# A change to a kernel

A Trainium2 kernel in Tile. Each change is traced through the code before it is run; then its result is given, and at the end why.

## The inputs

From the reference program:

~~~python
D_MODEL = 1024
BATCH = 1
SEQ = 256
DEPTH = 2
CTX_LEN = 256
GRID_W = 64
NORM_EPS = 1e-6
LRU_WIDTH = D_MODEL
LRU_BLOCKS = 16
LRU_BLOCK_W = LRU_WIDTH // LRU_BLOCKS
CONV_WIDTH = 4
RGLRU_C = 8.0
GLA_HEADS = 4
GLA_DK = D_MODEL // 2 // GLA_HEADS
GLA_DV = D_MODEL // GLA_HEADS
GLA_GATE_RANK = 16
GLA_TAU = 16.0
GLA_CHUNK = 64
ATT_HEADS = 8
ATT_KV_HEADS = 2
ATT_GROUP = ATT_HEADS // ATT_KV_HEADS
HEAD_DIM = 128
Q_BLOCK = 128
ROPE_THETA = 10000.0
ROPE_AXIS_DIM = HEAD_DIM // 2
D_FF = 4 * D_MODEL
N_BRANCHES = 3
BRANCH_WIDTH = D_MODEL
PROJ_WIDTHS = (LRU_WIDTH, LRU_WIDTH,
               GLA_HEADS * GLA_DK, GLA_HEADS * GLA_DK, GLA_HEADS * GLA_DV, GLA_HEADS * GLA_DV, 2 * GLA_GATE_RANK,
               ATT_HEADS * HEAD_DIM, ATT_KV_HEADS * HEAD_DIM, ATT_KV_HEADS * HEAD_DIM,
               N_BRANCHES * D_MODEL)
PROJ_SPLITS = tuple(sum(PROJ_WIDTHS[:i + 1]) for i in range(len(PROJ_WIDTHS) - 1))
D_PROJ = sum(PROJ_WIDTHS)
~~~

The reference program's inputs, by name, type and shape:

~~~text
x: float32 [1, 256, 1024]
c: float32 [1, 1024]
ctx: float32 [1, 256, 1024]
c_ctx: float32 [1024]
mod_w: float32 [2, 1024, 6144]
mod_b: float32 [2, 6144]
norm1_g: float32 [2, 1024]
norm2_g: float32 [2, 1024]
w_in: float32 [2, 1024, 9760]
conv_w: float32 [2, 4, 1024]
conv_b: float32 [2, 1024]
lru_a_w: float32 [2, 2, 16, 64, 64]
lru_a_b: float32 [2, 2, 1024]
lru_x_w: float32 [2, 2, 16, 64, 64]
lru_x_b: float32 [2, 2, 1024]
lru_lambda: float32 [2, 2, 1024]
gla_gate_w: float32 [2, 2, 16, 512]
gla_gate_b: float32 [2, 2, 512]
gla_norm_g: float32 [2, 256]
q_norm_g: float32 [2, 128]
k_norm_g: float32 [2, 128]
w_branch: float32 [2, 3, 1024, 1024]
w_out: float32 [2, 1024, 1024]
mlp_w1: float32 [2, 1024, 4096]
mlp_w2: float32 [2, 4096, 1024]
~~~

## The kernel

This version passes the check below.

~~~python
from contextlib import ExitStack
import concourse.bass as bass
import concourse.tile as tile
from concourse import mybir
from concourse._compat import with_exitstack
F32 = mybir.dt.float32
F32R = mybir.dt.float32r
U32 = mybir.dt.uint32
AF = mybir.ActivationFunctionType
ALU = mybir.AluOpType
PSUM = bass.MemoryType.PSUM
D = 1024
KT = 8
T = 512
EPS = 1e-6
NT2, NT1 = 13, 15
LYS0, LYS1 = (3, 2, 2, 1, 0), (3, 2, 2, 1, 0)
MG = (0, 0, 4, 8, 8), (0, 0, 4, 8, 8)
QORD = "q0mmfq1mmmfummm", "q0mmfq1mmmmmmf"
WSPB, EBB, WRB = 3, 1, 3
NSPL = 5
WQ = 1
E_KC, E_QC, E_O, E_NEW, E_DEC, E_K, E_V, E_KT, E_PT = "V", "S", "S", "S", "G", "S", "S", "V", "V"
E_LYH, E_LXH, E_LXL = "S", "S", "V"
PMM = 4
NHP = 800
GZP, G0P = 2, 6
AHEAD = 800
L_SM, L_PT = 4.0, 1.5
M_A, M_S = 300, 2.0
NDVE = (0, 2, 5)
NL = 2
O_LX, O_LY, O_GQ, O_GK, O_GV, O_GR, O_GZ = 0, 1024, 2048, 2560, 3072, 4096, 5120
O_AQ, O_AK, O_AV, O_BG = 5152, 6176, 6432, 6688
PCOLS = {}
_n = 0
for _name, _w in (("n1", 8), ("n2", 8), ("modb", 48), ("cw", 32), ("cb", 8), ("ab", 16), ("xb", 16),
                  ("lam", 16), ("gb", 8), ("gng", 2), ("qg", 1), ("kg", 1)):
    PCOLS[_name] = (_n, _n + _w)
    _n += _w
NPAR = _n
def weight_order(l):
    o = []
    o += [("in", O_LY + 128 * i) for i in range(8)]
    o += [("in", O_LX + 128 * i) for i in range(8)]
    def head(h):
        return ([("in", O_GK + 128 * h), ("in", O_GQ + 128 * h)]
                + [("tok", O_GV + 256 * h, j) for j in range(4) if h % 2 == 0]
                + [("in", O_GR + 256 * h), ("in", O_GR + 256 * h + 128)])
    def merge(b, i):
        return [("br", b, i), ("in", O_BG + 1024 * b + 128 * i)]
    for h in range(2):
        o += head(h)
    for i in range(4):
        o += merge(0, i)
    o += head(2)
    for i in range(4, 8):
        o += merge(0, i)
    o += head(3)
    for c in (O_AK, O_AQ, O_AQ + 512):
        o += [("tok", c, j) for j in range(4)]
    for b in (1, 2):
        for i in range(8):
            o += merge(b, i)
    o += [("out", i) for i in range(8)]
    for c in range(5):
        if c < 4:
            o += [("w1", 8 * c + i) for i in range(8)]
        if c > 0:
            o += [("w2", c - 1, i) for i in range(8)]
    return o
class Tokens:
    def __init__(self, t, first):
        self.t, self.first = t, first
    def __getitem__(self, key):
        p, k, s = key
        return self.t[p, k, s.start - self.first:(T if s.stop is None else s.stop) - self.first]
@with_exitstack
def trunk_kernel(ctx: ExitStack, tc: tile.TileContext, out: bass.AP, d: dict):
    nc = tc.nc
    V, S, G, P = nc.vector, nc.scalar, nc.gpsimd, nc.tensor
    const = ctx.enter_context(tc.tile_pool(name="const", bufs=1))
    wraw = ctx.enter_context(tc.tile_pool(name="wraw", bufs=WRB))
    wsp = ctx.enter_context(tc.tile_pool(name="wsp", bufs=WSPB))
    hp = ctx.enter_context(tc.tile_pool(name="hp", bufs=1))
    yp = ctx.enter_context(tc.tile_pool(name="yp", bufs=2))
    bigp = ctx.enter_context(tc.tile_pool(name="bigp", bufs=1))
    lp = ctx.enter_context(tc.tile_pool(name="lp", bufs=1))
    t2 = ctx.enter_context(tc.tile_pool(name="t2", bufs=NT2))
    t1 = ctx.enter_context(tc.tile_pool(name="t1", bufs=NT1))
    sm = ctx.enter_context(tc.tile_pool(name="sm", bufs=2))
    ps_mm = ctx.enter_context(tc.tile_pool(name="ps_mm", bufs=PMM, space=PSUM))
    ps_mx = ctx.enter_context(tc.tile_pool(name="ps_mx", bufs=8 - PMM, space=PSUM))
    def tmp():
        return t2.tile([128, 512], F32, name="t2")
    def tmp1(dt=F32, shape=(128, 256)):
        return t1.tile(list(shape), dt, name="t1")
    def rsqrt(dst, src, scale, eps):
        n = src.shape[-1]
        V.tensor_scalar(dst, src, scale, eps, op0=ALU.mult, op1=ALU.add)
        G.tensor_tensor(dst, dst, mhalf[:, :n], op=ALU.pow)
    def cp(e):
        return {"V": V.tensor_copy, "S": S.copy, "G": G.tensor_copy}[e]
    def mx():
        return ps_mx.tile([128, 512], F32, name="mx")
    ident = const.tile([128, 128], F32, name="ident")
    masks = const.tile([128, 2, 128], F32, name="masks")
    rmask = const.tile([128, 512], F32, name="rmask")
    par = const.tile([128, NL, NPAR], F32, name="par")
    cs = const.tile([128, KT, 32], F32, name="cs")
    ones = const.tile([128, 128], F32, name="ones")
    meanc = const.tile([128, 1], F32, name="meanc")
    epsc = const.tile([128, 1], F32, name="epsc")
    G.memset(cs, 0.0)
    c8 = const.tile([128, KT, 2], F32, name="c8")
    nc.sync.dma_start(c8, d["cs"])
    nc.sync.dma_start(ident, d["ident"])
    mhalf = const.tile([128, 16], F32, name="mhalf")
    G.memset(mhalf, -0.5)
    G.memset(ones, 1.0)
    G.memset(meanc, 1.0)
    G.memset(epsc, 1e-30)
    pick = const.tile([128, 2, 32], F32, name="pick")
    G.memset(pick, 0.0)
    for b in range(2):
        G.memset(pick[:, b, b:b + 1], 1.0)
    def pc(l, name, a=0, n=None):
        lo, hi = PCOLS[name]
        return par[:, l, lo + a:hi if n is None else lo + a + n]
    th = const.tile([128, KT, 2], F32, name="th")
    S.activation(th, c8, AF.Tanh, scale=0.5)
    V.scalar_tensor_tensor(th, th, 1.0, c8, op0=ALU.add, op1=ALU.mult)
    V.tensor_scalar(cs[:, :, 0:2], th, 0.5, None, op0=ALU.mult)
    def load_x():
        x = bigp.tile([128, KT, T], F32, name="big")
        for k in range(0, KT, 2):
            nc.sync.dma_start(x[:, k:k + 2, :], d["xt"][:, k:k + 2, :])
        return x
    x1 = load_x()
    nc.sync.dma_start(par, d["par"])
    order = {(l,) + w: i for i, (l, w) in enumerate((l, w) for l in range(NL) for w in weight_order(l))}
    def weight(*key, hi=None, lo=None, ahead=AHEAD):
        with tc.high_priority(ahead):
            r = wraw.tile([128, 1024], F32, name="wraw")
            nc.sync.dma_start(r, d["wt"][order[key]])
            wh = wsp.tile([128, 1024], F32R, name="wh")
            wl = wsp.tile([128, 1024], F32R, name="wl")
            if hi == "V":
                V.tensor_copy(wh, r)
            else:
                S.copy(wh, r)
            (G if lo == "G" else V).tensor_tensor(wl, r, wh.bitcast(F32), op=ALU.subtract)
        return wh, wl
    clock = [0.0]
    tasks = []
    busy = [False]
    def mm(o, a, b, **kw):
        clock[0] += b.shape[-1] * (4 if b.dtype == F32 else 1) / 2400
        P.matmul(o, a, b, **kw)
    def tp(o, a):
        clock[0] += a.shape[-1] * 2 / 2400
        P.transpose(o, a, ident)
    def step(t):
        busy[0] = True
        try:
            t[0] = clock[0] + next(t[1])
        except StopIteration:
            tasks.remove(t)
        busy[0] = False
    def tick():
        while not busy[0] and tasks:
            t = min(tasks, key=lambda t: t[0])
            if t[0] > clock[0]:
                break
            step(t)
    def spawn(gen):
        tasks.append([clock[0], gen])
    def finish(done=lambda: not tasks):
        while not done():
            t = min(tasks, key=lambda t: t[0])
            clock[0] = max(clock[0], t[0])
            step(t)
    done = set()
    def need(l, *us):
        finish(lambda: all((l, u) in done for u in us))
    def chain(*gens):
        for g in gens:
            yield from g
    def gemm(w, xh, xl, c0, c1=T):
        wh, wl = (a.rearrange("p (k m) -> p k m", k=8) for a in w)
        n = c1 - c0
        ps = ps_mm.tile([128, 512], F32, name="mm")
        for k in range(KT):
            a, b = xh[:, k, c0:c1], xl[:, k, c0:c1]
            tick()
            mm(ps[:, :n], wh[:, k, :], a, start=k == 0, stop=False)
            mm(ps[:, :n], wh[:, k, :], b, start=False, stop=False)
            mm(ps[:, :n], wl[:, k, :], a, start=False, stop=k == KT - 1)
        return ps[:, :n]
    def gemm_tok(l, c, hh, hl, ts):
        ps = {t: ps_mm.tile([128, 512], F32, name="mm") for t in ts}
        for j in range(4):
            wh, wl = (a.rearrange("p (k m) -> p k m", k=2) for a in weight(l, "tok", c, j))
            for t in ts:
                s = slice(128 * t, 128 * t + 128)
                for i in range(2):
                    k = 2 * j + i
                    tick()
                    mm(ps[t], hh[:, k, s], wh[:, i, :], start=k == 0, stop=False)
                    mm(ps[t], hh[:, k, s], wl[:, i, :], start=False, stop=False)
                    mm(ps[t], hl[:, k, s], wh[:, i, :], start=False, stop=k == KT - 1)
        return ps
    def split_to(hi, lo, src):
        S.copy(hi, src)
        V.tensor_tensor(lo, src, hi.bitcast(F32), op=ALU.subtract)
    modT = [lp.tile([128, 48, 2], F32, name=f"modT{l}") for l in range(NL)]
    def mod_cols(l, n, terms, nk, dsts):
        ps = mx()
        for k in range(nk):
            w, r = terms(k)
            for j in range(4):
                mm(ps[32 * j:32 * j + 32, :n], w, r(n * j), start=k == 0, stop=k == nk - 1)
        sb = tmp1()
        S.copy(sb[:, :n], ps[:, :n])
        yield 0.0
        pt = mx()
        m = n // 128
        for i in range(m):
            tp(pt[:, 128 * i:128 * i + 128], sb[:, 128 * i:128 * i + 128])
        src = pt[:, :n].rearrange("p (i j b) -> p j i b", i=m, j=4)[:, :, :, 0:2]
        q = 4 // len(dsts)
        for h, o in enumerate(dsts):
            dst = modT[l][:, o:o + q * m, :].rearrange("p (j i) b -> p j i b", j=q)
            bia = pc(l, "modb", o, q * m).rearrange("p (j i) -> p j i", j=q).unsqueeze(3).to_broadcast([128, q, m, 2])
            V.tensor_tensor(dst, src[:, q * h:q * h + q], bia, op=ALU.add)
    def mods(l, us, pace, nd=KT):
        halves = [(u, j) for u in us for j in range(2)]
        def load(u, j, k):
            with tc.high_priority(M_A):
                t = tmp()
                nc.sync.dma_start(t, d["mod_w"][l, u][:, k, 512 * j:512 * j + 512])
            return t
        def turn():
            if last:
                for _ in last[0]:
                    pass
                if last[2]:
                    done.add((l, last[1]))
        last = None
        for u, j in halves:
            bs = (0, 1) if l == 0 or u < 2 else (1,)
            acc = [tmp() for _ in bs]
            terms = [(pick[:, b, :], a) for a, b in zip(acc, bs)]
            nx = load(u, j, 0)
            for k in range(KT):
                t, nx = nx, load(u, j, k + 1) if k + 1 < KT else None
                if k >= nd:
                    terms.append((cs[:, k, :], t))
                    continue
                for a, b in zip(acc, bs):
                    c = cs[:, k, b:b + 1]
                    if k == 0:
                        S.activation(a, t, AF.Copy, scale=c)
                    else:
                        V.scalar_tensor_tensor(a, t, c, a, op0=ALU.mult, op1=ALU.add)
                yield pace
            yield M_S
            g = mod_cols(l, 128, lambda i, terms=terms: (terms[i][0], lambda c: terms[i][1][:, c:c + 128]),
                         len(terms), (4 * u if j == 0 else 8 + 4 * u,) if u < 2 else (8 * u + 4 * j,))
            next(g)
            turn()
            last = g, u, j
        yield pace
        turn()
    def mod_load(l, u, h, tag):
        t = yp.tile([128, KT, 2, 256], F32, name="modw", tag=tag)
        src = d["mod_w"][l, u]
        if u < 2:
            nc.sync.dma_start(t, src.rearrange("p k (h c) -> p k h c", h=2)[:, :, :, 256 * h:256 * h + 256])
        else:
            nc.sync.dma_start(t.rearrange("p k h c -> p k (h c)"), src[:, :, 512 * h:512 * h + 512])
        return t
    def mod_half(l, u, h, t):
        dsts = (4 * u + 2 * h, 8 + 4 * u + 2 * h) if u < 2 else (8 * u + 4 * h, 8 * u + 4 * h + 2)
        for _ in mod_cols(l, 128, lambda k: (cs[:, k, :], lambda c: t[:, k, c // 256, c % 256:c % 256 + 128]), KT,
                          dsts):
            pass
    def norm_stats(x, c0, c1=T):
        n = c1 - c0
        nt = n // 128
        acc = tmp()
        S.activation(acc[:, :n], x[:, 0, c0:c1], AF.Square)
        for k in range(1, KT):
            sq = tmp()
            S.activation(sq[:, :n], x[:, k, c0:c1], AF.Square)
            V.tensor_tensor(acc[:, :n], acc[:, :n], sq[:, :n], op=ALU.add)
        ps = mx()
        for t in range(nt):
            P.matmul(ps[:, t:t + 1], acc[:, 128 * t:128 * t + 128], meanc, start=True, stop=True)
        rs = sm.tile([128, 4], F32, name="rs")
        rsqrt(rs[:, :nt], ps[:, :nt], 1.0 / D, EPS)
        pb = mx()
        for t in range(nt):
            dg = tmp1()
            V.tensor_scalar(dg[:, :128], ident, rs[:, t:t + 1], None, op0=ALU.mult)
            P.matmul(pb[:, 128 * t:128 * t + 128], ones, dg[:, :128], start=True, stop=True)
        sb = tmp()
        S.copy(sb[:, :n], pb[:, :n])
        return pb, sb
    def norm_mul(l, which):
        a = sm.tile([128, 8, 2], F32, name="amul")
        g = pc(l, "n1" if which == 1 else "n2").unsqueeze(2).to_broadcast([128, 8, 2])
        return (hp.tile([128, KT, T], F32R, name="hh"), hp.tile([128, KT, T], F32R, name="hl"), a, g)
    def norm_apply(l, which, x, c0, c1, st, hn, ks):
        n = c1 - c0
        sh0, sc0 = (0, 8) if which == 1 else (24, 32)
        hh, hl, a, g = hn
        k0, k1, s0, s1 = ks[0], ks[-1] + 1, c0 // 256, c1 // 256
        V.scalar_tensor_tensor(a[:, k0:k1, s0:s1], modT[l][:, sc0 + k0:sc0 + k1, s0:s1], 1.0, g[:, k0:k1, s0:s1],
                               op0=ALU.add, op1=ALU.mult)
        for k in ks:
            h = tmp()
            if k % 2:
                G.tensor_tensor(h[:, :n], x[:, k, c0:c1], st[1][:, :n], op=ALU.mult)
            else:
                V.tensor_tensor(h[:, :n], x[:, k, c0:c1], st[0][:, :n], op=ALU.mult)
            for s in range(s0, s1):
                c = slice(256 * s - c0, 256 * s - c0 + 256)
                sc, sh = a[:, k, s:s + 1], modT[l][:, sh0 + k, s:s + 1]
                if k in NDVE:
                    V.tensor_scalar(h[:, c], h[:, c], sc, sh, op0=ALU.mult, op1=ALU.add)
                else:
                    S.activation(h[:, c], h[:, c], AF.Identity, scale=sc, bias=sh)
            split_to(hh[:, k, c0:c1], hl[:, k, c0:c1], h[:, :n])
    hn1 = norm_mul(0, 1)
    mq = [mod_load(0, q // 2, q % 2, ("yh", "yl")[q % 2]) for q in range(WQ)]
    first = [weight(0, "in", O_LY + 128 * i, hi="V", ahead=0) for i in range(2)]
    mq += [mod_load(0, q // 2, q % 2, ("yh", "yl")[q % 2]) for q in range(WQ, 4)]
    st = norm_stats(x1, 0)
    for q in range(4):
        mod_half(0, q // 2, q % 2, mq[q])
        norm_apply(0, 1, x1, 0, T, st, hn1, range(2 * q, 2 * q + 2))
    c2 = const.tile([128, NL, 2, 16], F32, name="c2")
    lam = const.tile([128, NL, 16], F32, name="lam")
    la = const.tile([128, NL, 16], F32, name="la")
    lb = const.tile([128, NL, 16], F32, name="lb")
    lc = const.tile([128, NL, 16], F32, name="lc")
    lo_, hi_ = PCOLS["lam"]
    V.tensor_copy(lam, par[:, :, lo_:hi_])
    S.activation(la, lam, AF.Abs)
    S.activation(la, la, AF.Exp, scale=-1.0)
    V.tensor_scalar(lb, la, 2.0, None, op0=ALU.add)
    V.reciprocal(lb, lb)
    V.tensor_tensor(la, la, lb, op=ALU.mult)
    V.tensor_tensor(lb, la, la, op=ALU.mult)
    V.tensor_scalar(lc, lb, 1.0 / 17, 1.0 / 15, op0=ALU.mult, op1=ALU.add)
    for n in (13, 11, 9, 7, 5, 3, 1):
        V.tensor_tensor(lc, lc, lb, op=ALU.mult)
        V.tensor_scalar(lc, lc, 1.0 / n, None, op0=ALU.add)
    V.tensor_tensor(lc, lc, la, op=ALU.mult)
    V.tensor_scalar(lam, lam, -1.0, 0.0, op0=ALU.mult, op1=ALU.max)
    V.scalar_tensor_tensor(lam, lc, 2.0, lam, op0=ALU.mult, op1=ALU.add)
    V.tensor_scalar(c2[:, :, 0, :], lam, -4.0, None, op0=ALU.mult)
    V.tensor_scalar(c2[:, :, 1, :], lam, 2.0, None, op0=ALU.mult)
    habx = const.tile([128, NL, 32], F32, name="habx")
    lo_, _ = PCOLS["ab"]
    _, hi_ = PCOLS["xb"]
    V.tensor_scalar(habx, par[:, :, lo_:hi_], 0.5, None, op0=ALU.mult)
    for l in range(NL):
        last = l == NL - 1
        c0 = 256 if last else 0
        n0 = T - c0
        x = x1
        hh, hl = hn1[:2]
        if l == 0:
            nc.sync.dma_start(masks, d["masks"])
            nc.sync.dma_start(rmask, d["rmask"])
        def ytiles(tag):
            if last:
                y = yp.tile([128, KT, T], F32R, name="yp", tag=tag)
                return Tokens(y, 0), Tokens(y, 256)
            return (Tokens(yp.tile([128, KT, T], F32R, name="yh"), 0), Tokens(yp.tile([128, KT, T], F32R, name="yl"), 0))
        y1h, y1l = ytiles("yh")
        ge = {}
        ws_ = [yp.tile([128, 4, 2, T], F32, name="lru", tag=t) for t in ("yh", "yl")]
        ws_.append((yp if last else bigp).tile([128, 4, 2, T], F32, name="lru", tag="yl" if last else "big"))
        def gate_y(i):
            w = first[i] if l == 0 and i < 2 else weight(l, "in", O_LY + 128 * i, hi=E_LYH)
            ps = gemm(w, hh, hl, c0)
            ge[i] = x[:, i, :256] if last else tmp()
            S.activation(ge[i], ps, AF.Gelu_apprx_tanh)
        xcs = {}
        def lru_conv(i):
            ps = gemm(weight(l, "in", O_LX + 128 * i, hi=E_LXH, lo=E_LXL, ahead=AHEAD if l or i > 1 else 0), hh, hl, 0)
            xc = xcs[i] = tmp()
            S.activation(xc, ps, AF.Identity, scale=pc(l, "cw", 8 + i, 1), bias=pc(l, "cb", i, 1))
            x3, p3 = (a.rearrange("p (s t) -> p s t", s=2) for a in (xc, ps))
            for k, (a, b) in ((0, (1, 256)), (2, (0, 255)), (3, (0, 254))):
                V.scalar_tensor_tensor(x3[:, :, a:b], p3[:, :, a + k - 1:b + k - 1], pc(l, "cw", 8 * k + i, 1),
                                       x3[:, :, a:b], op0=ALU.mult, op1=ALU.add)
        def lru_gates(i):
            xc = xcs.pop(i)
            gw = sm.tile([128, 4, 128], F32, name="gw")
            nc.sync.dma_start(gw, d["lruw"][l, i])
            rt, tt, ix = (t[:, i % 4] for t in ws_)
            for dd in range(2):
                for q, dst in ((0, rt), (1, ix)):
                    pg = mx()
                    P.matmul(pg, gw[:, 2 * dd + q, :], xc, start=True, stop=True)
                    S.activation(dst[:, dd, :], pg, AF.Tanh, scale=0.5,
                                 bias=habx[:, l, 16 * q + 8 * dd + i:16 * q + 8 * dd + i + 1])
                c2p = c2[:, l, 1, 8 * dd + i:8 * dd + i + 1]
                S.activation(tt[:, dd, :], rt[:, dd, :], AF.Tanh, scale=c2p, bias=c2p)
                V.scalar_tensor_tensor(ix[:, dd, :], ix[:, dd, :], 1.0, xc, op0=ALU.add, op1=ALU.mult)
        def lru_decay(i):
            rt = ws_[0][:, i % 4]
            for dd in range(2):
                c2m = c2[:, l, 0, 8 * dd + i:8 * dd + i + 1]
                S.activation(rt[:, dd, :], rt[:, dd, :], AF.Exp, scale=c2m, bias=c2m)
        def lru_scan(i):
            rt, tt, ix = (t[:, i % 4] for t in ws_)
            for dd in range(2):
                a, u, h = rt[:, dd, :], tt[:, dd, :], ix[:, dd, :]
                V.scalar_tensor_tensor(u, a, 1.0, u, op0=ALU.add, op1=ALU.mult)
                V.tensor_tensor(u, u, h, op=ALU.mult)
                if dd == 0:
                    V.tensor_tensor_scan(h, a, u, 0.0, op0=ALU.mult, op1=ALU.add)
                else:
                    V.tensor_tensor_scan(h[:, 255::-1], a[:, 255::-1], u[:, 255::-1], 0.0, op0=ALU.mult, op1=ALU.add)
                    V.tensor_tensor_scan(h[:, 511:255:-1], a[:, 511:255:-1], u[:, 511:255:-1], h[:, 0:1],
                                         op0=ALU.mult, op1=ALU.add)
            y = rt[:, 0, c0:]
            V.tensor_tensor(y, ix[:, 0, c0:], ix[:, 1, c0:], op=ALU.add)
            V.tensor_tensor(y, y, ge[i], op=ALU.mult)
            split_to(y1h[:, i, c0:], y1l[:, i, c0:], y)
        def gla_z():
            wz = tmp1(F32, (128, KT, 32))
            nc.sync.dma_start(wz, d["wz"][l])
            wzs = t2.tile([128, KT, 64], F32R, name="wzs", tag="t2")
            split_to(wzs[:, :, :32], wzs[:, :, 32:], wz)
            pz = mx()
            for k in range(KT):
                def hi():
                    P.matmul(pz[:64, :], wzs[:, k, :], hh[:, k, :], start=k == 0, stop=k == KT - 1)
                if k == 0:
                    hi()
                P.matmul(pz[:32, :], wzs[:, k, :32], hl[:, k, :], start=False, stop=False)
                if k:
                    hi()
            zt = tmp()
            zs = t2.tile([128, 512], F32R, name="zs", tag="t2")
            S.copy(zt[:32, :], pz[32:64, :])
            V.tensor_tensor(zt[:32, :], pz[:32, :], zt[:32, :], op=ALU.add)
            S.copy(zs[:32, :], zt[:32, :])
            S.copy(zs[64:96, :], zt[:32, :])
            V.tensor_tensor(zs[32:64, :], zt[:32, :], zs[:32, :].bitcast(F32), op=ALU.subtract)
            return zs
        def c64(t):
            return t.rearrange("p (c t) -> p c t", c=8)
        def gla_gates(h):
            gts = []
            eb = sm.tile([128, 2, 512], F32, name="eb", bufs=EBB)
            gwr = tmp1(F32, (128, 2, 128))
            nc.sync.dma_start(gwr[:96], d["glaw"][l, :, :, 128 * h:128 * h + 128])
            gws = tmp1(F32R, (128, 2, 128))
            S.copy(gws[:96], gwr[:96])
            V.tensor_tensor(gws[64:96], gwr[64:96], gws[64:96].bitcast(F32), op=ALU.subtract)
            for dd in range(2):
                pg = mx()
                P.matmul(pg, gws[:96, dd, :], zs[:96, :], start=True, stop=True)
                bz = pc(l, "gb", 4 * dd + h, 1)
                e, g = eb[:, dd, :], tmp()
                S.activation(e, pg, AF.Abs, bias=bz)
                V.tensor_scalar(g, pg, bz, 0.0, op0=ALU.add, op1=ALU.min)
                gts.append((e, g))
            S.activation(eb, eb, AF.Exp, scale=-1.0)
            S.activation(eb, eb, AF.Ln, bias=1.0)
            bs = []
            for dd, (e, g) in enumerate(gts):
                V.tensor_tensor(g, g, e, op=ALU.subtract)
                if dd == 0:
                    V.tensor_tensor_scan(e, rmask, g, 0.0, op0=ALU.mult, op1=ALU.add)
                else:
                    V.tensor_tensor_scan(e[:, ::-1], rmask, g[:, ::-1], 0.0, op0=ALU.mult, op1=ALU.add)
                bs.append(e)
            return bs
        v2 = {}
        def gla_proj(h):
            pk = gemm(weight(l, "in", O_GK + 128 * h), hh, hl, 0)
            k_ = tmp()
            cp(E_K)(k_, pk)
            pq = gemm(weight(l, "in", O_GQ + 128 * h), hh, hl, c0)
            q_ = tmp()
            S.activation(q_[:, c0:], pq, AF.Copy, scale=128.0 ** -0.5)
            if h % 2 == 0:
                for t, ps in gemm_tok(l, O_GV + 256 * h, hh, hl, range(4)).items():
                    for a in range(2):
                        v2[h + a, t] = tmp1()
                        cp(E_V)(v2[h + a, t], ps[:, 256 * a:256 * a + 256])
            v_ = [v2.pop((h, t)) for t in range(4)]
            return k_, q_, v_
        LYS = LYS0, LYS1
        ly = iter(range(8))
        for j in range(LYS[l][0]):
            gate_y(next(ly))
        lru_conv(0)
        for i in range(0, 8, 2):
            lru_conv(i + 1)
            lru_gates(i)
            if i < 6:
                lru_conv(i + 2)
            lru_gates(i + 1)
            for j in range(2):
                lru_decay(i + j)
            tt = ws_[1][:, i % 4:i % 4 + 2]
            S.activation(tt, tt, AF.Sqrt, scale=0.25, bias=epsc)
            for j in range(LYS[l][i // 2 + 1]):
                gate_y(next(ly))
            for j in range(2):
                lru_scan(i + j)
            if i == GZP:
                zs = gla_z()
            if i == G0P:
                first_head = gla_gates(0), gla_proj(0)
        hg = sm.tile([128, 2], F32, name="hg")
        V.tensor_scalar(hg, pc(l, "gng"), 0.5, None, op0=ALU.mult)
        y2h, y2l = ytiles("yl")
        def gla(h):
            bs, (k_, q_, v_) = (gla_gates(h), gla_proj(h)) if h else first_head
            lo = c0 // 64
            nq = 8 - lo
            t0 = c0 // 128
            st = [[None] * 4 for _ in range(2)]
            pts, qhs, kts = [], [], []
            for dd in range(2):
                b = c64(bs[dd])
                il, im = (63, 31) if dd == 0 else (0, 32)
                f0, f1 = (0, 1) if dd == 0 else (1, 0)
                bl = b[:, :, il:il + 1]
                bm = b[:, lo:, im:im + 1]
                e2, e1 = tmp(), tmp()
                V.tensor_tensor(c64(e2), bl.to_broadcast([128, 8, 64]), b, op=ALU.subtract)
                S.activation(e2, e2, AF.Exp, scale=1.0 / 16)
                S.activation(e1, bs[dd], AF.Exp, scale=1.0 / 16)
                e1p = e1.rearrange("p (t f c) -> p t f c", t=4, f=2)
                dec = sm.tile([128, 4, 2], F32, name="dec")
                cp(E_DEC)(dec, e1p[:, :, :, il])
                e2p = e2.rearrange("p (t f c) -> p t f c", t=4, f=2)
                kp = k_.rearrange("p (t f c) -> p t f c", t=4, f=2)
                qp = q_.rearrange("p (t f c) -> p t f c", t=4, f=2)
                kh = e2
                khp = kh.rearrange("p (t f c) -> p t f c", t=4, f=2)
                V.tensor_tensor(khp, kp, e2p, op=ALU.mult)
                kc = tmp1(F32, (128, 4, 64))
                cp(E_KC)(kc, khp[:, :, f0, :])
                V.tensor_tensor(khp[:, :, f0, :], kc, dec[:, :, f1].unsqueeze(2).to_broadcast([128, 4, 64]),
                                op=ALU.mult)
                decp = sm.tile([128, 4], F32, name="decp")
                V.tensor_tensor(decp, dec[:, :, 0], dec[:, :, 1], op=ALU.mult)
                qh = e1
                qhp = qh.rearrange("p (t f c) -> p t f c", t=4, f=2)
                V.tensor_tensor(qhp[:, t0:], qp[:, t0:], e1p[:, t0:], op=ALU.mult)
                qc = tmp1(F32, (128, 4, 64))
                cp(E_QC)(qc[:, t0:], qhp[:, t0:, f1, :])
                V.tensor_tensor(qhp[:, t0:, f1, :], qc[:, t0:],
                                dec[:, t0:, f0].unsqueeze(2).to_broadcast([128, 4 - t0, 64]), op=ALU.mult)
                qhs.append(qh)
                em, en = tmp(), tmp()
                V.tensor_tensor(c64(em)[:, lo:], b[:, lo:], bm.to_broadcast([128, nq, 64]), op=ALU.subtract)
                S.activation(en[:, c0:], em[:, c0:], AF.Exp, scale=-1.0 / 16)
                S.activation(em[:, c0:], em[:, c0:], AF.Exp, scale=1.0 / 16)
                V.tensor_tensor(em[:, c0:], em[:, c0:], q_[:, c0:], op=ALU.mult)
                V.tensor_tensor(en[:, c0:], en[:, c0:], k_[:, c0:], op=ALU.mult)
                psc = mx()
                for t in range(t0, 4):
                    c = slice(128 * t, 128 * t + 128)
                    P.matmul(psc[:, c], en[:, c], em[:, c], start=True, stop=True)
                for t in range(t0, 4):
                    P.matmul(psc[64 * f0:64 * f0 + 64, 128 * t + 64 * f1:128 * t + 64 * f1 + 64],
                             kc[:, t, :], qc[:, t, :], start=True, stop=True)
                pt = tmp().rearrange("p (t c) -> p t c", t=4)
                G.memset(pt[:, t0:], 0.0)
                V.copy_predicated(pt[:, t0:, :], masks[:, dd:dd + 1, :].to_broadcast([128, 4 - t0, 128]).bitcast(U32),
                                  psc.rearrange("p (t c) -> p t c", t=4)[:, t0:, :])
                pts.append(pt)
                seq = (0, 1, 2, 3) if dd == 0 else (1, 0, 3, 2)
                pkt = mx()
                for t in seq[:3]:
                    P.transpose(pkt[:, 128 * t:128 * t + 128], kh[:, 128 * t:128 * t + 128], ident)
                kt = tmp()
                if dd == 0:
                    cp(E_KT)(kt[:, :384], pkt[:, :384])
                else:
                    S.copy(kt[:, :256], pkt[:, :256])
                    S.copy(kt[:, 384:], pkt[:, 384:])
                kts.append((kt, decp))
            for dd, (kt, decp) in enumerate(kts):
                seq = (0, 1, 2, 3) if dd == 0 else (1, 0, 3, 2)
                cur = None
                for j, t in enumerate(seq):
                    st[dd][t] = cur
                    if j == 3:
                        break
                    pu = mx()
                    P.matmul(pu[:, :256], kt[:, 128 * t:128 * t + 128], v_[t], start=True, stop=True)
                    new = tmp1()
                    if cur is None:
                        cp(E_NEW)(new, pu[:, :256])
                    else:
                        V.scalar_tensor_tensor(new, cur, decp[:, t:t + 1], pu[:, :256], op0=ALU.mult, op1=ALU.add)
                    cur = new
            pt = tmp().rearrange("p (t c) -> p t c", t=4)
            V.tensor_tensor(pt[:, t0:], pts[0][:, t0:], pts[1][:, t0:], op=ALU.add)
            ss = sm.tile([128, 4], F32, name="gss")
            rs = sm.tile([128, 4], F32, name="grs")
            on = [tmp1() for _ in range(4 - t0)]
            for t in range(t0, 4):
                c = slice(128 * t, 128 * t + 128)
                po = mx()
                mm = [(pt[:, t, :], v_[t])]
                mm += [(qhs[dd][:, c], st[dd][t]) for dd in range(2) if st[dd][t] is not None]
                for j, (a, b) in enumerate(mm):
                    P.matmul(po[:, :256], a, b, start=j == 0, stop=j == len(mm) - 1)
                o = on[t - t0]
                S.activation(o, po[:, :256], AF.Square, accum_out=ss[:, t:t + 1])
                cp(E_O)(o, po[:, :256])
            rsqrt(rs[:, t0:], ss[:, t0:], 1.0 / 256, EPS)
            for t in range(t0, 4):
                o = on[t - t0]
                V.tensor_scalar(o, o, rs[:, t:t + 1], None, op0=ALU.mult)
            ys = []
            for j in range(2):
                pr = gemm(weight(l, "in", O_GR + 256 * h + 128 * j), hh, hl, c0)
                y = tmp()
                S.activation(y[:, c0:], pr, AF.Tanh, scale=0.5)
                V.scalar_tensor_tensor(y[:, c0:], y[:, c0:], 1.0, pr, op0=ALU.add, op1=ALU.mult)
                ys.append(y)
            for j, y in enumerate(ys):
                po = mx()
                for t in range(t0, 4):
                    P.transpose(po[:, 128 * t:128 * t + 128], on[t - t0][:, 128 * j:128 * j + 128], ident)
                V.scalar_tensor_tensor(y[:, c0:], po[:, c0:], hg[:, j:j + 1], y[:, c0:],
                                       op0=ALU.mult, op1=ALU.mult)
                split_to(y2h[:, 2 * h + j, c0:], y2l[:, 2 * h + j, c0:], y[:, c0:])
        m = None
        def merge(b, i, yh, yl):
            pb = gemm(weight(l, "br", b, i), yh, yl, c0)
            pg = gemm(weight(l, "in", O_BG + 1024 * b + 128 * i), hh, hl, c0)
            g = tmp()
            S.activation(g[:, c0:], pg, AF.Tanh, scale=0.5)
            if b == 0:
                V.scalar_tensor_tensor(m[:, i, :], g[:, c0:], 1.0, pb, op0=ALU.add, op1=ALU.mult)
            else:
                V.scalar_tensor_tensor(g[:, c0:], g[:, c0:], 1.0, pb, op0=ALU.add, op1=ALU.mult)
                V.tensor_tensor(m[:, i, :], m[:, i, :], g[:, c0:], op=ALU.add)
            if b == 2:
                split_to(mh[:, i, c0:], ml[:, i, c0:], m[:, i, :])
        m = x[:, :, :256] if last else bigp.tile([128, KT, T], F32, name="big")
        for h in range(4):
            gla(h)
            for i in range(MG[l][h], MG[l][h + 1]):
                merge(0, i, y1h, y1l)
        rt_ = tmp().rearrange("p (a b) -> p a b", a=4)
        nc.sync.dma_start(rt_, d["ropeg"][l])
        cst = tmp().rearrange("p (a b c) -> p a b c", a=2, b=2)
        nc.sync.dma_start(cst, d["ropec"])
        tab = [tmp().rearrange("p (a b c) -> p a b c", a=2, b=2) for _ in range(2)]
        for a in range(2):
            for b in range(2):
                V.tensor_tensor(tab[a][:, b], cst[:, b],
                                rt_[:, 2 * a + b:2 * a + b + 1, :].to_broadcast([128, 2, 128]), op=ALU.mult)
        def rope(dst, src, a, t):
            tw = tmp1()
            s3 = src.rearrange("p (h x) -> p h x", h=2)
            d3 = dst.rearrange("p (h x) -> p h x", h=2)
            s5 = src.rearrange("p (q f x) -> p q f x", q=4, f=2)
            t5 = tw.rearrange("p (q f x) -> p q f x", q=4, f=2)
            sn = tab[a][:, 1, t].rearrange("p (q f x) -> p q f x", q=2, f=2)
            for h in range(2):
                V.tensor_tensor(t5[:, 2 * h:2 * h + 2], s5[:, 2 * h:2 * h + 2, ::-1, :], sn, op=ALU.mult)
            V.tensor_tensor(d3, s3, tab[a][:, 0, t].unsqueeze(1).to_broadcast([128, 2, 128]), op=ALU.mult)
            V.tensor_tensor(dst, dst, tw, op=ALU.add)
        ssk = sm.tile([128, 8], F32, name="ssk")
        ks = [tmp1() for _ in range(4)]
        av = []
        for t, ps in gemm_tok(l, O_AK, hh, hl, range(4)).items():
            for j in range(2):
                S.activation(ks[t][:, 128 * j:128 * j + 128], ps[:, 128 * j:128 * j + 128], AF.Square,
                             accum_out=ssk[:, 2 * t + j:2 * t + j + 1])
            S.copy(ks[t], ps[:, :256])
            a = tmp1()
            V.tensor_copy(a, ps[:, 256:])
            av.append(a)
        rsk = sm.tile([128, 8], F32, name="rsk")
        rsqrt(rsk, ssk, 1.0 / 128, EPS)
        for t in range(4):
            for j in range(2):
                V.tensor_scalar(ks[t][:, 128 * j:128 * j + 128], ks[t][:, 128 * j:128 * j + 128],
                                rsk[:, 2 * t + j:2 * t + j + 1], None, op0=ALU.mult)
            if t >= 2:
                kr = tmp1()
                rope(kr, ks[t], 1, t - 2)
                ks[t] = kr
        kT = []
        for j in range(2):
            pt = mx()
            for t in range(4):
                P.transpose(pt[:, 128 * t:128 * t + 128], ks[t][:, 128 * j:128 * j + 128], ident)
            k_ = tmp()
            S.activation(k_[:, :256], pt[:, :256], AF.Copy, scale=pc(l, "kg"))
            S.copy(k_[:, 256:], pt[:, 256:])
            kT.append(k_)
        y3h, y3l = ytiles("yl")
        t0 = c0 // 128
        def gqa_q(j):
            qT = []
            ssq = sm.tile([128, 4, 4 - t0], F32, name="ssq")
            qss = {}
            for t, pq in gemm_tok(l, O_AQ + 512 * j, hh, hl, range(t0, 4)).items():
                for g in range(2):
                    ps = pq[:, 256 * g:256 * g + 256]
                    q = tmp1()
                    for a in range(2):
                        S.activation(q[:, 128 * a:128 * a + 128], ps[:, 128 * a:128 * a + 128], AF.Square,
                                     accum_out=ssq[:, 2 * g + a, t - t0:t - t0 + 1])
                    if t < 2:
                        S.copy(q, ps)
                    else:
                        rope(q, ps, 0, t - 2)
                    qss[g, t] = q
            for g in range(2):
                for a in range(2):
                    pt = mx()
                    for t in range(t0, 4):
                        P.transpose(pt[:, 128 * t:128 * t + 128], qss[g, t][:, 128 * a:128 * a + 128], ident)
                    q = tmp()
                    if not last:
                        S.activation(q[:, :256], pt[:, :256], AF.Copy, scale=pc(l, "qg"))
                    S.copy(q[:, 256:], pt[:, 256:])
                    qT.append(q)
            rs = sm.tile([128, 4, 4 - t0], F32, name="rsq")
            rsqrt(rs.rearrange("p a b -> p (a b)"), ssq.rearrange("p a b -> p (a b)"), 1.0, 128.0 * EPS)
            return qT, rs
        def attend(j, gs, qT, rs):
            for g in gs:
                po = mx()
                for t in range(t0, 4):
                    nk = 4 if t >= 2 else 2
                    r = rs[:, g, t - t0:t - t0 + 1]
                    psc = mx()
                    mm(psc[:, :128 * nk], qT[g][:, 128 * t:128 * t + 128], kT[j][:, :128 * nk], start=True, stop=True)
                    mxs = sm.tile([128, 4], F32, name="mxs", bufs=4)
                    V.tensor_reduce(mxs[:, 0:1], psc[:, :128 * nk], axis=mybir.AxisListType.X, op=ALU.max)
                    V.tensor_scalar(mxs[:, 1:2], mxs[:, 0:1], r, -1.0, op0=ALU.mult, op1=ALU.mult)
                    p = tmp()
                    S.activation(p[:, :128 * nk], psc[:, :128 * nk], AF.Exp, scale=r, bias=mxs[:, 1:2],
                                 accum_out=mxs[:, 2:3])
                    V.reciprocal(mxs[:, 3:4], mxs[:, 2:3])
                    V.tensor_scalar(p[:, :128 * nk], p[:, :128 * nk], mxs[:, 3:4], None, op0=ALU.mult)
                    yield L_SM
                    pt = mx()
                    for i in range(nk):
                        tp(pt[:, 128 * i:128 * i + 128], p[:, 128 * i:128 * i + 128])
                    pT = tmp()
                    cp(E_PT)(pT[:, :128 * nk], pt[:, :128 * nk])
                    yield L_PT
                    for i in range(nk):
                        mm(po[:, 128 * t:128 * t + 128], av[i][:, 128 * j:128 * j + 128],
                           pT[:, 128 * i:128 * i + 128], start=i == 0, stop=i == nk - 1)
                split_to(y3h[:, 4 * j + g, c0:], y3l[:, 4 * j + g, c0:], po[:, c0:])
        mi = iter(range(8))
        qs = {}
        for st_ in QORD[l]:
            if st_ == "q":
                qs[len(qs)] = gqa_q(len(qs))
            elif st_ in "01":
                for g in ((0, 1), (2, 3)):
                    spawn(attend(int(st_), g, *qs[int(st_)]))
            elif st_ == "f":
                finish()
            elif st_ == "m":
                merge(1, next(mi), y2h, y2l)
            elif st_ == "u" and l == 0:
                spawn(mods(0, range(2, 6), 2.8, KT - 2))
        if l:
            finish()
        mh, ml = ytiles("yh")
        for i in range(8):
            merge(2, i, y3h, y3l)
        need(l, 2)
        ga = sm.tile([128, 8, 2], F32, name="ga1")
        V.tensor_scalar(ga, modT[l][:, 16:24, :], 0.5, None, op0=ALU.mult)
        if l == 0:
            x = load_x()
        def residual(i, ps, s0, a, b):
            for s in range(a // 256, b // 256):
                c = slice(256 * s, 256 * s + 256)
                V.scalar_tensor_tensor(x[:, i, c], ps[:, 256 * s - a:256 * s - a + 256], s0[:, i, s:s + 1], x[:, i, c],
                                       op0=ALU.mult, op1=ALU.add)
        hn = None
        halves = ((256, 512),) if last else ((0, 256), (256, 512))
        if last:
            mq = [mod_load(l, 5, h, ("yh", "yl")[h]) for h in range(2)]
        for a, b in halves:
            for i in range(8):
                residual(i, gemm(weight(l, "out", i), mh, ml, a, b), ga, a, b)
            if hn is None:
                hn = norm_mul(l, 2)
            if last:
                mod_half(l, 5, 0, mq[0])
            with tc.high_priority(NHP):
                st = norm_stats(x, a, b)
            if last:
                mod_half(l, 5, 1, mq[1])
                done.add((l, 5))
            need(l, 3, 4)
            with tc.high_priority(NHP):
                norm_apply(l, 2, x, a, b, st, hn, range(8))
        hh, hl = hn[:2]
        hid = {}
        def up(c, i, a, b):
            uh, ul = hid[c]
            ps = gemm(weight(l, "w1", 8 * c + i), hh, hl, a, b)
            r, r2 = tmp()[:, :b - a], tmp()[:, :b - a]
            S.activation(r, ps, AF.Relu)
            V.scalar_tensor_tensor(r2, ps, 0.0, r, op0=ALU.max, op1=ALU.mult)
            split_to(uh[:, i, a:b], ul[:, i, a:b], r2)
        def down(c, i, a, b):
            residual(i, gemm(weight(l, "w2", c, i), *hid[c], a, b), modT[l][:, 40:48, :], a, b)
        for c in range(5):
            if c < 4:
                hid[c] = ytiles(("yh", "yl")[c % 2])
                n = NSPL if c == 0 and not last else 0
                for a, b in halves:
                    for i in range(n):
                        up(c, i, a, b)
                for i in range(n, 8):
                    up(c, i, c0, T)
            if c == 0:
                need(l, 5)
            if c == 4 and not last:
                need(1, 0, 1)
                hn1 = norm_mul(l + 1, 1)
                for a, b in halves[::-1]:
                    for i in range(8):
                        down(3, i, a, b)
                    with tc.high_priority(NHP):
                        norm_apply(l + 1, 1, x, a, b, norm_stats(x, a, b), hn1, range(8))
            elif c > 0:
                for i in range(8):
                    down(c - 1, i, c0, T)
                    if c == 4:
                        nc.sync.dma_start(out[:, i, :], x[:, i, 256:])
            if l == 0 and c == 0:
                spawn(mods(1, range(5), 4.5))
        x1 = x
_DIN = ("wt", "mod_w", "xt", "cs", "par", "lruw", "glaw", "wz", "ropeg", "ropec", "ident", "masks", "rmask")
def layout(inp):
    import numpy as np
    f = np.float32
    A = {k: np.asarray(v) for k, v in inp.items()}
    a = {}
    def ktile(w, c, n):
        return w[:, c:c + n].reshape(8, 128, n).transpose(1, 0, 2)
    tiles = []
    for l in range(NL):
        for w in weight_order(l):
            if w[0] == "in":
                tiles.append(ktile(A["w_in"][l], w[1], 128))
            elif w[0] == "tok":
                tiles.append(ktile(A["w_in"][l], w[1], 512)[:, 2 * w[2]:2 * w[2] + 2])
            elif w[0] == "br":
                tiles.append(ktile(A["w_branch"][l, w[1]], 128 * w[2], 128))
            elif w[0] == "out":
                tiles.append(ktile(A["w_out"][l], 128 * w[1], 128))
            elif w[0] == "w1":
                tiles.append(ktile(A["mlp_w1"][l], 128 * w[1], 128))
            else:
                tiles.append(ktile(A["mlp_w2"][l][1024 * w[1]:1024 * w[1] + 1024], 128 * w[2], 128))
    a["wt"] = np.stack([t.reshape(128, 1024) for t in tiles])
    mw = A["mod_w"].reshape(NL, 8, 128, 12, 512)
    mw = mw[:, :, :, [0, 2, 1, 3] + list(range(4, 12))]
    a["mod_w"] = np.ascontiguousarray(mw.reshape(NL, 8, 128, 6, 1024).transpose(0, 3, 2, 1, 4))
    xt = np.concatenate([A["ctx"][0], A["x"][0]], axis=0).T
    a["xt"] = np.ascontiguousarray(xt.reshape(8, 128, T).transpose(1, 0, 2))
    a["cs"] = np.stack([A["c_ctx"].reshape(8, 128).T, A["c"][0].reshape(8, 128).T], axis=2)
    par = np.zeros((128, NL, NPAR), f)
    def put(l, name, v):
        lo, hi = PCOLS[name]
        par[:, l, lo:hi] = v.reshape(hi - lo, 128).T
    for l in range(NL):
        put(l, "n1", A["norm1_g"][l])
        put(l, "n2", A["norm2_g"][l])
        put(l, "modb", A["mod_b"][l])
        put(l, "cw", A["conv_w"][l])
        put(l, "cb", A["conv_b"][l])
        put(l, "ab", A["lru_a_b"][l])
        put(l, "xb", A["lru_x_b"][l])
        put(l, "lam", A["lru_lambda"][l])
        put(l, "gb", A["gla_gate_b"][l])
        put(l, "gng", A["gla_norm_g"][l])
        put(l, "qg", A["q_norm_g"][l])
        put(l, "kg", A["k_norm_g"][l])
    a["par"] = par
    lruw = np.zeros((NL, 8, 128, 4, 128), f)
    for dd in range(2):
        for q, name in enumerate(("lru_a_w", "lru_x_w")):
            w = A[name][:, dd].reshape(NL, 8, 2, 64, 64)
            for s in range(2):
                lruw[:, :, 64 * s:64 * s + 64, 2 * dd + q, 64 * s:64 * s + 64] = w[:, :, s]
    a["lruw"] = lruw
    glaw = np.zeros((NL, 3, 32, 2, 512), f)
    for dd in range(2):
        glaw[:, :, 16 * dd:16 * dd + 16, dd] = A["gla_gate_w"][:, None, dd]
    glaw = glaw.reshape(NL, 96, 2, 512)
    a["glaw"] = glaw
    a["wz"] = np.stack([ktile(A["w_in"][l], O_GZ, 32) for l in range(NL)])
    dim = np.arange(128)
    swap = dim ^ 32
    rg = np.stack([A["q_norm_g"], A["q_norm_g"][:, swap], A["k_norm_g"], A["k_norm_g"][:, swap]], axis=1)
    a["ropeg"] = np.ascontiguousarray(np.broadcast_to(rg[:, None], (NL, 128, 4, 128)))
    t = np.arange(256)
    inv = (f(10000.0) ** (-np.arange(0, 64, 2, dtype=f) / f(64))).astype(f)
    ang = np.where(dim[None] < 64, (t // 64).astype(f)[:, None], (t % 64).astype(f)[:, None]) * inv[dim % 32][None]
    ang = ang.astype(f)
    sgn = np.where(dim % 64 < 32, f(-1), f(1))
    rc = np.stack([np.cos(ang), np.sin(ang) * sgn[None]]).astype(f)
    a["ropec"] = np.ascontiguousarray(rc.reshape(2, 2, 128, 128).transpose(2, 0, 1, 3))
    a["ident"] = np.eye(128, dtype=f)
    j = np.arange(128)
    a["masks"] = np.stack([(j[:, None] <= j[None]).astype(f), (j[:, None] >= j[None]).astype(f)], axis=1)
    a["rmask"] = np.ascontiguousarray(np.broadcast_to((np.arange(T) % 64 != 0).astype(f), (128, T)))
    return {k: np.ascontiguousarray(v) for k, v in a.items()}
def kernel(**inputs):
    import numpy as np
    import concourse.bacc as bacc
    from concourse.bass_utils import run_bass_kernel_spmd
    nc = bacc.Bacc("TRN2", target_bir_lowering=False, num_devices=1)
    arrays = layout(inputs)
    d = {n: nc.dram_tensor(n, arrays[n].shape, F32, kind="ExternalInput").ap() for n in _DIN}
    out = nc.dram_tensor("out", (128, 8, 256), F32, kind="ExternalOutput").ap()
    with tile.TileContext(nc) as tc:
        trunk_kernel(tc, out, d)
    r = run_bass_kernel_spmd(nc, [arrays], core_ids=[0])
    o = np.asarray(r.results[0]["out"])
    return np.ascontiguousarray(o.transpose(2, 1, 0).reshape(1, 256, 1024))
~~~

## The check

Each version is built for the chip and then run in the instruction-level simulator with its race detector on. The run must end, and the outputs must be finite and agree with the reference within bounds. A version can fail by a data race, a semaphore race, a deadlock, NaN or inf, wrong values, a read of memory that it has not written, or a refusal by the build. The simulator fills memory that was never written with NaN and refuses most reads of bytes that still belong to an earlier tile. Tile gives a tile its slot at its first write; tiles of one tag take their slots in the order in which the code first writes them, while other ready work may be reordered; a deadlock over slots is found when the kernel is built.

## Change 1, to the kernel above

~~~diff
--- before.py
+++ after.py
@@ -13,11 +13,11 @@
 KT = 8
 T = 512
 EPS = 1e-6
-NT2, NT1 = 13, 15
+NT2, NT1 = 10, 15
 LYS0, LYS1 = (3, 2, 2, 1, 0), (3, 2, 2, 1, 0)
 MG = (0, 0, 4, 8, 8), (0, 0, 4, 8, 8)
 QORD = "q0mmfq1mmmfummm", "q0mmfq1mmmmmmf"
-WSPB, EBB, WRB = 3, 1, 3
+WSPB, EBB, G2B, WRB = 3, 1, 3, 3
 NSPL = 5
 WQ = 1
 E_KC, E_QC, E_O, E_NEW, E_DEC, E_K, E_V, E_KT, E_PT = "V", "S", "S", "S", "G", "S", "S", "V", "V"
@@ -88,11 +88,14 @@
     lp = ctx.enter_context(tc.tile_pool(name="lp", bufs=1))
     t2 = ctx.enter_context(tc.tile_pool(name="t2", bufs=NT2))
     t1 = ctx.enter_context(tc.tile_pool(name="t1", bufs=NT1))
+    g2 = ctx.enter_context(tc.tile_pool(name="g2", bufs=G2B))
     sm = ctx.enter_context(tc.tile_pool(name="sm", bufs=2))
     ps_mm = ctx.enter_context(tc.tile_pool(name="ps_mm", bufs=PMM, space=PSUM))
     ps_mx = ctx.enter_context(tc.tile_pool(name="ps_mx", bufs=8 - PMM, space=PSUM))
     def tmp():
         return t2.tile([128, 512], F32, name="t2")
+    def gtmp():
+        return g2.tile([128, 512], F32, name="g2")
     def tmp1(dt=F32, shape=(128, 256)):
         return t1.tile(list(shape), dt, name="t1")
     def rsqrt(dst, src, scale, eps):
@@ -516,12 +519,12 @@
             S.activation(tt, tt, AF.Sqrt, scale=0.25, bias=epsc)
             for j in range(LYS[l][i // 2 + 1]):
                 gate_y(next(ly))
+            if i == G0P:
+                first_head = gla_gates(0), gla_proj(0)
             for j in range(2):
                 lru_scan(i + j)
             if i == GZP:
                 zs = gla_z()
-            if i == G0P:
-                first_head = gla_gates(0), gla_proj(0)
         hg = sm.tile([128, 2], F32, name="hg")
         V.tensor_scalar(hg, pc(l, "gng"), 0.5, None, op0=ALU.mult)
         y2h, y2l = ytiles("yl")
@@ -587,7 +590,7 @@
                 pkt = mx()
                 for t in seq[:3]:
                     P.transpose(pkt[:, 128 * t:128 * t + 128], kh[:, 128 * t:128 * t + 128], ident)
-                kt = tmp()
+                kt = gtmp()
                 if dd == 0:
                     cp(E_KT)(kt[:, :384], pkt[:, :384])
                 else:
@@ -631,7 +634,7 @@
             ys = []
             for j in range(2):
                 pr = gemm(weight(l, "in", O_GR + 256 * h + 128 * j), hh, hl, c0)
-                y = tmp()
+                y = gtmp()
                 S.activation(y[:, c0:], pr, AF.Tanh, scale=0.5)
                 V.scalar_tensor_tensor(y[:, c0:], y[:, c0:], 1.0, pr, op0=ALU.add, op1=ALU.mult)
                 ys.append(y)
@@ -646,7 +649,7 @@
         def merge(b, i, yh, yl):
             pb = gemm(weight(l, "br", b, i), yh, yl, c0)
             pg = gemm(weight(l, "in", O_BG + 1024 * b + 128 * i), hh, hl, c0)
-            g = tmp()
+            g = gtmp()
             S.activation(g[:, c0:], pg, AF.Tanh, scale=0.5)
             if b == 0:
                 V.scalar_tensor_tensor(m[:, i, :], g[:, c0:], 1.0, pb, op0=ALU.add, op1=ALU.mult)
@@ -821,7 +824,7 @@
         def up(c, i, a, b):
             uh, ul = hid[c]
             ps = gemm(weight(l, "w1", 8 * c + i), hh, hl, a, b)
-            r, r2 = tmp()[:, :b - a], tmp()[:, :b - a]
+            r, r2 = gtmp()[:, :b - a], gtmp()[:, :b - a]
             S.activation(r, ps, AF.Relu)
             V.scalar_tensor_tensor(r2, ps, 0.0, r, op0=ALU.max, op1=ALU.mult)
             split_to(uh[:, i, a:b], ul[:, i, a:b], r2)
~~~

### Trace

1. The hunks in order.
 - Constants: `NT2` 13 to 10, and a new `G2B` of 3.
 - Pool `g2` with `bufs=G2B`, and helper `gtmp()`, tag "g2", shape [128, 512] F32, 2 KiB per partition.
 - `first_head = gla_gates(0), gla_proj(0)` at `i == G0P` (6) moves ahead of `lru_scan(6)` and `lru_scan(7)`.
 - `kt`, `y` in `gla`, `g` in `merge`, and `r`, `r2` in `up` move from tag "t2" to tag "g2".

2. Space and names. 13 × 2 KiB becomes 10 × 2 KiB plus 3 × 2 KiB, so the SBUF total is unchanged. `WSPB, EBB, G2B, WRB = 3, 1, 3, 3` unpacks four values and leaves the others as they were. `gtmp` is a plain SBUF F32 tile, read and written by the same engines as before, so every operand stays legal.

3. Moved block: are its reads written in time? `gla_gates(0)` reads `zs`, set at `if i == GZP`, i = 2, four block indices earlier. `gla_proj` reads `hh, hl`, complete before the loop. The scans read `ws_`, `ge[6]` and `ge[7]`; the block writes none of these. `eb` is a separate `sm` tag with one buffer, and its next user is `gla_gates(1)`, after `gla(0)`. `y1h` is still filled before the first `merge(0, ...)`. The scans hold no PSUM, so the four "mm" tiles of `gemm_tok` are not affected. Closed.

4. t2 during the LRU of layer 0, where `ge` is `tmp()`. With `LYS0` = 3,2,2,1,0:
 - Trip i=0: ge0..4 and xc2, 6 slots.
 - Trip i=2: ge2..6 and xc4 make 6. After two scans, `gla_z` adds wzs, zt, zs to ge4,5,6 and xc4: 7.
 - Trip i=4: ge4..7, xc6, zs: 6.
 - Trip i=6 with the moved block: ge6, ge7, zs, two `g`, then k_ and q_: at most 7.
 All are within 10. In layer 1 `ge` lies in `x`, which lowers the count.

5. g2 with 3 slots. In a head: kt0, kt1, y0 take three, and y1 needs kt0's slot. The last reads of kt0 are the `pu` matmuls, which come before the `GR` gemms in the code and need nothing from y. The next user, a merge `g` or the next kt0, follows y's `split_to`. `up` needs r and r2, and the next r uses the third slot or a released one. A merge holds one. No cycle here.

6. t2 in `gla`, layer 0. At `dd = 1`, the first write of `en` comes with zs, k_, q_, e1 of dd 0 (in `qhs`), pt of dd 0, e2, e1, em, en live: 9. The `psc` matmuls end em and en before pt of dd 1 is needed, giving 8. kt is in the other pool. No task runs then: `spawn(mods(0, ...))` comes later, at "u". Fits.

7. t2 in `gla`, layer 1: can `mods(1, range(5), 4.5)` still be alive? It is spawned after chunk 0 of layer 0's MLP, and `need(1, 0, 1)` waits only for its first two units. A 512-column gemm costs 24·512/2400 = 5.12 µs of clock, ticked every 0.64. A pace of 4.5 then takes 8 ticks (5.12), and M_S takes 2.56. A half is about 43.5 µs, ten halves about 430.
 Clock up to layer 1's `gla(0)`: chunks 1 to 3 about 246, last downs 41, LRU gemms 61, first head 28, own mod matmuls about 12, near 388. So the tenth half is probably open during `gla(0)` or `gla(1)`.
 For u=4 `bs` is `(1,)`, so between yields the task holds `acc` and usually the prefetched `nx`. That makes 9 + 2 = 11 tiles against 10. This needs following.

8. Is the eleventh tile pinned at `en`? `acc` is: its reader is the matmul into a later "mx" tile, ordered behind this head's `psc`, which needs `en`. e2 is pinned too: its transposes go to `pkt`, an "mx" tile first written after `psc`. zs is pinned by later heads' gates.
 But `nx` is not. Its only reader is `V.scalar_tensor_tensor(a, t, c, a, ...)` (or the k = 0 activation, before which acc has not taken a slot). That instruction reads only `t`, `cs` and `acc`, and first-writes no tile. The following `load(u, j, k + 1)` waits for a slot behind `en`, but the accumulate does not depend on it. So it is ready work and may be issued while `en` waits; `nx` is then released and 10 remain: zs, k_, q_, e1, pt, e2, e1', em, en, acc. Exactly 10, so `en` gets its slot. The psc matmuls then release em and en, and pt and the waiting load proceed. At the M_S yield `nx` is None, also 10. No pinned set exceeds 10, provided the scheduler does take the ready accumulate ahead; that is the reordering the check's rules allow.

9. Could two `acc` tiles be held in that region? Two occur only for `l == 0 or u < 2`; units 0 and 1 of layer 1 are finished by `need(1, 0, 1)`. At a turn to the next half, `next(g)` emits the old acc's matmuls before the new acc is written. One acc only.

10. t2 in attention. rt_, cst and two tabs make 4, and the first two end. During `attend` of j=0: `tab[0]` 1 (`tab[1]` is last read by the rope of K), kT 2, qT 4, and one p for each of two tasks: 9. When one resumes, its `tp` calls read p before `pT` is first written, so pT takes p's slot. Merges tick meanwhile but draw `g` from g2. The "f" empties the tasks before `gqa_q(1)`, whose four qT replace the old ones. In layer 0 "u" follows the second "f". In layer 1 the tenth half ends at about 430, while attention begins past two more heads and eight merges, so mods is gone. Fits.

11. t2 in norms and MLP. `norm_stats` holds acc, squares one at a time, and sb; `norm_apply` holds sb and one h. Layer 0's mods hold at most two acc and two loads (terms for k = 6 and 7). About 7, within 10. `up` now takes none.

12. Unwritten bytes. kt of dd 1 is written in columns 0:256 and 384:512, and `seq[:3]` = 1, 0, 3 reads only those. `y[:, c0:]` and `g[:, c0:]` are written and read over the same range; r and r2 over `:b - a`. No stale column of a fresh g2 tile is read.

13. Weighing. Values and orderings are unchanged, space is equal, and g2 has no cycle. The riskiest access is the first write of `en` at dd 1 in layer 1 while the last mods half is open; it closes with exactly 10 pinned tiles, through the free accumulate on `nx`. The tight fit there and in `attend` leaves a deadlock as the remaining risk. The forecast is a pass.

Verdict before the run: it passes the check (chance of passing: 79 in 100).

### Result

The version passed the check. It also gave the right result on a Trainium2 chip.

## Why change 1 passed

A near version deadlocked:

~~~text
DeadlockException: Deadlock detected!
Tile t2_11053 (needed by I-11055, InstActivation from kernel.py::573) is waiting for a slot of tag 't2' (without tag= or offset=, a tile's tag is its name) of pool 't2' (bufs=10); all of that tag's slots are held by t2_10774, t2_10810, t2_10935, t2_10998, t2_11026, t2_11033, t2_11035, t2_11036, t2_11052, zs_10443.
Tile g2_11488 (needed by I-11489, InstActivation from kernel.py::638) is waiting for a slot of tag 'g2' (without tag= or offset=, a tile's tag is its name) of pool 'g2' (bufs=3); all of that tag's slots are held by g2_11154, g2_11188, g2_11451.
[cut]
~~~

From that version to this one:

~~~diff
--- before.py
+++ after.py
@@ -591,5 +591,5 @@
                 for t in seq[:3]:
                     P.transpose(pkt[:, 128 * t:128 * t + 128], kh[:, 128 * t:128 * t + 128], ident)
-                kt = tmp()
+                kt = gtmp()
                 if dd == 0:
                     cp(E_KT)(kt[:, :384], pkt[:, :384])
~~~

The tightest place is tag "t2", cut from 13 slots to 10, at the first write of `en` in the second direction of `gla` in layer 1, with the last layer-1 `mods` half open. Ten tiles are then pinned: `zs`, `k_`, `q_`, the first direction's `e1` and `pt`, the second's `e2`, `e1`, `em`, `en`, and one `mods` `acc`. `kt = gtmp()` keeps the first direction's `kt` out of that count.

With `kt = tmp()` it is the eleventh. The message fits: t2_11053, "needed by I-11055, InstActivation", is likely `en`, just after t2_11052 (`em`). Adjacent t2_11035 and t2_11036 are likely `e2, e1 = tmp(), tmp()`; t2_11033 is likely `kt`, t2_11026 `pt`, t2_10998 the first `e1`, t2_10774 and t2_10810 `k_` and `q_`, t2_10935 `acc`. The message names only `zs` by its own name.

None of these can be released: `kt` waits for `pu`, and `acc` for a later "mx" tile, both behind the `psc` that needs `en`. The g2_11488 wait is likely downstream. The unchanged kernel also keeps `kt` in "t2", protected by its 13 slots.

The rule comes from the check's text and the message, which show a tile waiting for a slot of a tag whose slots are all held; that the holders sit behind the waiter is read from the code.

The trace in hindsight. Step 8 decided it, counting "Exactly 10" pinned tiles with `kt` outside "t2"; the near version's ten holders plus the waiter are that set with `kt` added. No step that the forecast rests on is found false. Step 6's 8 at `pt` of dd 1 counts high: `k_` and `q_` are last read by the products that `psc` needs, so 6 remain there, which does not touch its peak of 9. The result settles the risk step 13 left open, a deadlock in this fit or in `attend`. The near message supports step 7's estimate that a `mods` half is still open there: the instruction ids suggest layer 1, likely head 0. Step 8 also assumed that the scheduler takes the accumulate on `nx` while `en` waits; the pass is consistent with that, and the message shows only ten holders, none needing to be `nx`.

To carry over. When a pool is split or shrunk, count the tiles whose release lies behind the next first write, including the accumulators of interleaved generator tasks, and compare that count with the slots. A tile already loaded whose only reader is ready and first-writes no tile need not be counted as pinned.
